# A change to a kernel

A Trainium2 kernel in Tile for eight cores. Each change is traced through the code before it is run; then its result is given, and at the end why.

## The inputs

From the reference program:

~~~python
D_MODEL = 1024
BATCH = 1
SEQ = 512
DEPTH = 2
GRID_W = 64
CTX_LEN = 256
HEAD_DIM = 64
FOURIER_GROUPS = 4
FOURIER_GROUP_DIM = 64
FOURIER_WIDTH = FOURIER_GROUPS * FOURIER_GROUP_DIM
RET_HEADS = 4
RET_DK = 64
RET_DV = 64
RET_QK_WIDTH = RET_HEADS * RET_DK
RET_WIDTH = RET_HEADS * RET_DV
RET_CHUNK = 128
ATT_HEADS = 8
ATT_KV_HEADS = 2
ATT_GROUP = ATT_HEADS // ATT_KV_HEADS
ATT_WIDTH = ATT_HEADS * HEAD_DIM
ATT_KV_WIDTH = ATT_KV_HEADS * HEAD_DIM
WINDOW = 128
ATT_BLOCK = 128
KEY_SPAN = ATT_BLOCK + 2 * WINDOW
D_MIX = FOURIER_WIDTH + RET_WIDTH + ATT_WIDTH
D_FF = 2816
N_MOD = 9
ROPE_BASE = 10000.0
ROPE_AXIS_PAIRS = HEAD_DIM // 4
NORM_EPS = 1e-6
NEG_INF = -1e30
IN_SIZES = (FOURIER_WIDTH, RET_QK_WIDTH, RET_QK_WIDTH, RET_WIDTH, RET_WIDTH, ATT_WIDTH, ATT_KV_WIDTH, ATT_KV_WIDTH)
IN_OFFSETS = tuple(int(o) for o in np.cumsum(IN_SIZES)[:-1])
D_IN = int(sum(IN_SIZES))
kernel_name = 'hybrid_fourier_retention_swa_macaron_dit'
def setup_float32(seed: int = 0) -> dict:
    key = jax.random.key(0)
    ks = jax.random.split(key, 16)
    nrm = jax.random.normal
    f32 = jnp.float32
    x = nrm(ks[0], (BATCH, SEQ, D_MODEL), f32)
    c = nrm(ks[1], (BATCH, D_MODEL), f32)
    ctx = nrm(ks[2], (BATCH, CTX_LEN, D_MODEL), f32)
    c_ctx = nrm(ks[3], (D_MODEL,), f32)
    norm_w = 1.0 + 0.05 * nrm(ks[4], (DEPTH, 3, D_MODEL), f32)
    w_ada = nrm(ks[5], (DEPTH, D_MODEL, N_MOD * D_MODEL), f32) * (0.5 * D_MODEL ** -0.5)
    b_ada = 0.02 * nrm(ks[6], (DEPTH, N_MOD * D_MODEL), f32)
    ffn_w_in = nrm(ks[7], (DEPTH, 2, D_MODEL, 2 * D_FF), f32) * (D_MODEL ** -0.5)
    ffn_w_out = nrm(ks[8], (DEPTH, 2, D_FF, D_MODEL), f32) * (D_FF ** -0.5)
    w_in = nrm(ks[9], (DEPTH, D_MODEL, D_IN), f32) * (D_MODEL ** -0.5)
    w_o = nrm(ks[10], (DEPTH, D_MIX, D_MODEL), f32) * (D_MIX ** -0.5)
    base_logit = jnp.asarray(np.log(2.0 ** (5.0 + np.arange(RET_HEADS)) - 1.0).astype(np.float32))
    ret_decay = base_logit[None, None, :] + 0.1 * nrm(ks[11], (DEPTH, 2, RET_HEADS), f32)
    ret_gn_w = 1.0 + 0.05 * nrm(ks[12], (DEPTH, RET_WIDTH), f32)
    attn_sink = 0.5 * nrm(ks[13], (DEPTH, ATT_HEADS), f32)
    final_norm_w = 1.0 + 0.05 * nrm(ks[14], (D_MODEL,), f32)
    return {'x': x, 'c': c, 'ctx': ctx, 'c_ctx': c_ctx, 'norm_w': norm_w, 'w_ada': w_ada, 'b_ada': b_ada,
            'ffn_w_in': ffn_w_in, 'ffn_w_out': ffn_w_out, 'w_in': w_in, 'w_o': w_o, 'ret_decay': ret_decay,
            'ret_gn_w': ret_gn_w, 'attn_sink': attn_sink, 'final_norm_w': final_norm_w}
def setup_float32(seed=0):
    import zlib
    import numpy as np
    out = dict(_drawn_inputs(seed))
    spreads = {}
    factors = {'ret_gn_w': 8.0, 'attn_sink': 44.893}
    for name, (base, spread) in spreads.items():
        noise = np.random.default_rng([zlib.crc32(name.encode()), seed]).standard_normal(out[name].shape)
        drawn = base * np.exp(spread * noise) if base else spread * noise
        out[name] = jnp.asarray(drawn.astype(out[name].dtype))
    for name, factor in factors.items():
        out[name] = (out[name] * factor).astype(out[name].dtype)
    return out
def setup_inputs():
    return {k: jnp.asarray(v).astype(jnp.bfloat16) for k, v in setup_float32(0).items()}
~~~

## The kernel

This version passes the check below. Parts that the changes do not touch are left out, as marked.

~~~python
import contextlib
import numpy as np
import ml_dtypes
from concourse import mybir, bass
from concourse.kernels.custom_comms.mesh import (
    tile_mesh_allgather_device,
    tile_mesh_einops_device,
)
BF = mybir.dt.bfloat16
F32 = mybir.dt.float32
I32 = mybir.dt.int32
ALU = mybir.AluOpType
ACT = mybir.ActivationFunctionType
AX = mybir.AxisListType
GROUP = [list(range(8))]
D_FF = 2816
FS = D_FF // 8
FT = [(0, 128), (128, 128), (256, 96)]
EPS = 1e-6
NEG = -1e30
RS_C = (0.37494554, -1.2510608, 1.8761166)
def input_shard_spec():
    return {}
def _tables():
# ... lines 25 to 41 left out
    t["cos"] = np.tile(np.cos(ang), (2, 1)).astype(b)
    t["sin"] = np.tile(np.sin(ang), (2, 1)).astype(b)
# ... lines 44 to 55 left out
    t["chan"] = np.tile(cs.reshape(128, 64), (4, 1)).astype(b)
# ... lines 57 to 65 left out
def kernel(tc, ins, outs):
    nc = tc.nc
    pid = nc.sync.partition_id()
    tabs = {k: nc.inline_tensor(v, name="tb_" + k) for k, v in _tables().items()}
    T = 32
    N = 256
    with contextlib.ExitStack() as es:
        P = lambda name, bufs=1, **kw: es.enter_context(tc.tile_pool(name=name, bufs=bufs, **kw))
        cst = P("cst")
        wp = P("wp")
        hp = P("hp")
        xp = P("xp")
        wk = P("wk", 1)
# ... lines 79 to 81 left out
        E = mybir.EngineType
        es.enter_context(tc.manual_schedule(engines={E.PE, E.DVE, E.Activation, E.SP}))
        last = {}
        def psum(shape, dt=F32):
            return pp.tile(shape, dt, tag="ps", name="ps")
        def mm(out, lhsT, rhs, start, stop):
            last["pe"] = nc.tensor.matmul(out, lhsT=lhsT, rhs=rhs, start=start, stop=stop)
            return last["pe"]
        slow = []
        def bleed(n=1):
            while n > 0 and slow:
                n -= 1
                for g in list(slow):
                    if next(g, slow) is slow:
                        slow.remove(g)
        def settle():
            while slow:
                bleed()
        class Woven:
            def __getattr__(self, name):
                op = getattr(nc.vector, name)
                def call(*a, **k):
                    r = op(*a, **k)
                    bleed()
                    return r
                return call
        V = Woven()
        def sync_after(inst, on):
            tc.add_manual_dep(
                inst.ins,
                on.ins.name,
                mybir.DependencyInfo(mybir.DependencyClass.Sync, mybir.DependencyReason.DATA),
                reason="pace",
            )
        def load(t, src):
            return nc.sync.dma_start(out=t, in_=src)
        def load2(t, src):
            return nc.scalar.dma_start(out=t, in_=src)
        queue = []
        def later(cost, t, src):
            queue.append((cost, t, src))
        def mark(name):
            queue.append(name)
        def pop():
            item = queue.pop(0)
            if isinstance(item, str):
                return 0.0
            cost, t, src = item
            if callable(t):
                t, src = t()
            sync_after(load(t, src), last["pe"])
            return cost
        debt = [0.0]
        def tick(budget=0.6):
            debt[0] += budget
            while queue and debt[0] > 0:
                debt[0] -= pop()
        def need(name):
            while name in queue:
                pop()
        dec = cst.tile([128, 4], BF, name="dec")
        rows = cst.tile([56, 128], BF, name="rows")
        rows2 = cst.tile([15, 128], BF, name="rows2")
        rows1 = cst.tile([19, 128], BF, name="rows1")
        r128 = lambda ap: ap.rearrange("(a b) -> a b", b=128)
        load2(rows1[0:8, :], r128(ins["c"][0]))
        load2(rows1[8:16, :], r128(ins["c_ctx"]))
        ident = cst.tile([128, 128], BF, name="ident")
        load2(ident[:], tabs["ident"][:, :])
        load2(rows[0:48, :], ins["norm_w"].rearrange("l n (a b) -> (l n a) b", b=128))
        load2(rows[48:56, :], r128(ins["final_norm_w"]))
        ada_groups = [(0, 0, 3, None), (0, 3, 6, 0), (1, 0, 3, 6), (1, 3, 3, 9), (1, 6, 3, 12)]
        wada = {}
        def ada_parts(gi):
            l, i0, n, r0 = ada_groups[gi]
            src = ins["w_ada"][l].rearrange("(k p) f -> p k f", p=128)[:, :, bass.ds(pid * (n * 128) + i0 * 1024, n * 128)]
            step = 4 if gi == 0 else 6 // n
            out = []
            for k in range(0, 8, step):
                def part(k=k):
                    if k == 0:
                        wada[gi] = wp.tile([128, 8, n * 128], BF, tag=("wada3", "wada6", "wada3", "wada6", "wada3")[gi], name="wada")
                    return wada[gi][:, k : k + step, :], src[:, k : k + step, :]
                out.append((0.6, part, None))
            return out
        load(rows1[16:19, :], r128(ins["b_ada"][0, bass.ds(pid * 384, 384)]))
        for c, f, _ in ada_parts(0):
            load(*f())
        xin = cst.tile([96, 1024], BF, name="xin")
        load(xin[64:96, :], ins["ctx"][0, bass.ds(pid * 32, 32), :])
        load(xin[0:32, :], ins["x"][0, bass.ds(pid * 32, 32), :])
        load(xin[32:64, :], ins["x"][0, bass.ds(pid * 32 + 256, 32), :])
        w1 = {}
        w2 = {}
        def ffn_parts(l, i):
            src = ins["ffn_w_in"][l, i].rearrange("(k p) f -> p k f", p=128)
            out = []
            for gu in range(2):
                for k in range(0, 8, 2):
                    def half(gu=gu, k=k):
                        if gu == 0 and k == 0:
                            w1[l, i] = wp.tile([128, 8, 2, FS], BF, tag="w1", name="w1", bufs=2)
                        return w1[l, i][:, k : k + 2, gu, :], src[:, k : k + 2, bass.ds(pid * FS + gu * D_FF, FS)]
                    out.append((0.55, half, None))
            for f, (o, n) in enumerate(FT):
                def part(f=f, o=o, n=n):
                    if f == 0:
                        w2[l, i] = wp.tile([128, 3, 1024], BF, tag="w2", name="w2", bufs=2)
                    return w2[l, i][0:n, f, :], ins["ffn_w_out"][l, i, bass.ds(pid * FS + o, n), :]
                out.append((0.8, part, None))
            return out
        wm = {}
        wo = {}
        def mix_parts(l):
            src = ins["w_in"][l].rearrange("(k p) f -> p k f", p=128)
            hd = pid // 2
            kv = pid // 4
            out = []
            for o, n, off in (
                (0, 64, pid * 64 + 1280),
                (64, 64, hd * 64 + 256),
                (128, 64, kv * 64 + 1792),
                (192, 64, hd * 64 + 512),
                (256, 64, hd * 64),
                (320, 32, pid * 32 + 1024),
                (352, 64, kv * 64 + 1920),
                (416, 32, pid * 32 + 768),
                (448, 32, hd * 128 + 800 - pid * 32),
            ):
                def part(o=o, n=n, off=off):
                    if o == 0:
                        wm[l] = wp.tile([128, 8, 480], BF, tag="wm", name="wm")
                    return wm[l][:, :, o : o + n], src[:, :, bass.ds(off, n)]
                out.append((0.75 if n == 64 else 0.45, part, None))
            for o, n, off in ((0, 64, pid * 64 + 512), (64, 32, pid * 32), (96, 32, pid * 32 + 256)):
                def part(o=o, n=n, off=off):
                    if o == 0:
                        wo[l] = wp.tile([128, 1024], BF, tag="wo", name="wo")
                    return wo[l][o : o + n, :], ins["w_o"][l, bass.ds(off, n), :]
                out.append((0.4 if n == 64 else 0.2, part, None))
            return out
        w00 = ffn_parts(0, 0)
        for c_, f, _ in w00[:4]:
            load(*f())
        load(
            dec[:].rearrange("p (a b) -> p a b", b=1),
            ins["ret_decay"].rearrange("l d h -> (l d) h")[:, bass.ds(pid // 2, 1)].partition_broadcast(128),
        )
        load(rows2[0:6, :], r128(ins["b_ada"][0, bass.ds(pid * 768 + 3072, 768)]))
        load(rows2[6:9, :], r128(ins["b_ada"][1, bass.ds(pid * 384, 384)]))
        load(rows2[9:12, :], r128(ins["b_ada"][1, bass.ds(pid * 384 + 3072, 384)]))
        load(rows2[12:15, :], r128(ins["b_ada"][1, bass.ds(pid * 384 + 6144, 384)]))
        tbl = {}
        def table(cost, name, src=None, shape=None, dt=BF):
            src = tabs[name][:, :] if src is None else src
            t = cst.tile(shape or [128, 128], dt, name="t_" + name)
            tbl[name] = t
            later(cost, t[:], src)
            return t
        ones = cst.tile([128, 128], BF, name="ones")
        nc.vector.memset(ones[:], 1.0)
        inv_d = cst.tile([128, 128], BF, name="inv_d")
        nc.vector.memset(inv_d[:], 1.0 / 1024)
        eps_hi = cst.tile([1, 96], BF, name="eps_hi")
        eps_lo = cst.tile([1, 96], BF, name="eps_lo")
        hi = float(np.float32(EPS).astype(ml_dtypes.bfloat16))
        nc.vector.memset(eps_hi[:], hi)
        nc.vector.memset(eps_lo[:], EPS - hi)
        dist = cst.tile([128, 1152], F32, name="dist")
        nc.gpsimd.iota(
            dist[:], pattern=[[1, 1152]], base=-384, channel_multiplier=-1, allow_small_or_imprecise_dtypes=True
        )
        cols1 = cst.tile([128, 19], F32, name="cols1")
        cth = cst.tile([128, 16], F32, name="cth")
        cond = cst.tile([128, 16], BF, name="cond")
        pst = psum([128, 19], BF)
        nc.tensor.transpose(pst[:], rows1[:], ident[0:19, 0:19])
        nc.vector.tensor_copy(cols1[:], pst[:])
        nc.scalar.activation(out=cth[:], in_=cols1[:, 0:16], func=ACT.Tanh, scale=0.5)
        dfw = cst.tile([128, 896], F32, name="dfw")
        drv = cst.tile([128, 896], F32, name="drv")
        d0 = dist[:, 0:896]
        nc.vector.tensor_scalar(out=dfw[:], in0=d0, scalar1=0.0, scalar2=1e30, op0=ALU.is_lt, op1=ALU.mult)
        nc.vector.tensor_scalar(out=cth[:], in0=cth[:], scalar1=0.5, scalar2=0.5, op0=ALU.mult, op1=ALU.add)
        nc.vector.tensor_tensor(out=cond[:], in0=cth[:], in1=cols1[:, 0:16], op=ALU.mult)
        nc.vector.tensor_scalar(out=drv[:], in0=d0, scalar1=0.0, scalar2=1e30, op0=ALU.is_gt, op1=ALU.mult)
        nc.vector.tensor_tensor(out=dfw[:], in0=dfw[:], in1=d0, op=ALU.max)
        nc.vector.scalar_tensor_tensor(out=drv[:], in0=d0, scalar=-1.0, in1=drv[:], op0=ALU.mult, op1=ALU.max)
        condv = cond[:].rearrange("p (c k) -> p k c", c=2)
        lg = cst.tile([128, 4], F32, name="lg")
        lgt = cst.tile([128, 4], F32, name="lgt")
        lga = cst.tile([128, 4], F32, name="lga")
        lg768 = cst.tile([128, 4], F32, name="lg768")
        nlg = cst.tile([128, 4], F32, name="nlg")
        cols = cst.tile([128, 56], F32, name="cols")
        cols2 = cst.tile([128, 15], F32, name="cols2")
        def log_decay_a():
            nc.scalar.activation(out=lga[:], in_=dec[:], func=ACT.Abs)
            nc.scalar.activation(out=lga[:], in_=lga[:], func=ACT.Exp, scale=-1.0)
        def log_decay_b():
            nc.scalar.activation(out=lga[:], in_=lga[:], func=ACT.Ln, bias=1.0)
            nc.scalar.activation(out=lgt[:], in_=lga[:], func=ACT.Tanh)
            p = psum([128, 15], BF)
            nc.tensor.transpose(p[:], rows2[:], ident[0:15, 0:15])
            nc.vector.tensor_copy(cols2[:], p[:])
            nc.vector.tensor_scalar(out=lgt[:], in0=dec[:], scalar1=0.0, scalar2=None, op0=ALU.min)
            nc.vector.tensor_tensor(out=lg[:], in0=lgt[:], in1=lga[:], op=ALU.subtract)
            nc.vector.tensor_scalar(out=lg[:], in0=lg[:], scalar1=-1e-20, scalar2=None, op0=ALU.min)
            nc.vector.tensor_scalar(out=lg768[:], in0=lg[:], scalar1=768.0, scalar2=None, op0=ALU.mult)
            nc.vector.tensor_scalar(out=nlg[:], in0=lg[:], scalar1=-1.0, scalar2=None, op0=ALU.mult)
        mods = {}
        def ada(gi):
            l, i0, n, r0 = ada_groups[gi]
            pm_ = psum([128, n, 2])
            for j in range(n):
                for k in range(8):
                    mm(pm_[:, j, :], wada[gi][:, k, j * 128 : (j + 1) * 128], condv[:, k, :], k == 0, k == 7)
            own = cst.tile([128, n, 2], F32, name="modown%d" % gi)
            own_i = nc.vector.tensor_tensor(
                out=own[:], in0=pm_[:], in1=(cols1[:, 16:19] if r0 is None else cols2[:, r0 : r0 + n]).unsqueeze(2).to_broadcast([128, n, 2]), op=ALU.add
            )
            allm = cst.tile([128, 8, n * 2], F32, name="modall%d" % gi)
            tile_mesh_allgather_device(
                tc, allm[:], own[:].rearrange("p a b -> p (a b)"), "R p f -> S p R f", replica_groups=GROUP
            )
            mv = allm[:].rearrange("p r (a c) -> p (r a) c", c=2)
            return own_i, (l, i0, n, mv)
        def ada_finish(state):
            l, i0, n, mv = state
            for i in range(n):
                src = mv[:, i * 8 : (i + 1) * 8, :].rearrange("p k c -> p c k")
                t = cst.tile([128, 2, 8], F32, name="mod%d_%d" % (l, i0 + i))
                kind = (i0 + i) % 3
                nrm = (i0 + i) // 3
                if kind == 1:
                    wv = cols[:, (l * 3 + nrm) * 8 : (l * 3 + nrm) * 8 + 8].unsqueeze(1).to_broadcast([128, 2, 8])
                    nc.vector.scalar_tensor_tensor(out=t[:], in0=src, scalar=1.0, in1=wv, op0=ALU.add, op1=ALU.mult)
                elif kind == 2 and nrm != 1:
                    nc.vector.tensor_scalar(out=t[:], in0=src, scalar1=0.25, scalar2=None, op0=ALU.mult)
                else:
                    nc.vector.tensor_copy(t[:], src)
                mods[l, i0 + i] = t
        CH = []
        for n_, (name, ci) in enumerate((("a", 0), ("b", 0), ("c", 1))):
            c = Obj()
            c.name, c.ci, c.slot = name, ci, n_
            c.h = hp.tile([128, 8, T], F32, name="h_" + name)
            CH.append(c)
        A, B, C = CH
        def load_h():
            sq = wk.tile([128, 8, 96], BF, tag="sq_all", name="sq")
            pxs = []
            for m0 in (0, 4):
                px = psum([128, 4, 96], BF)
                for m in range(4):
                    nc.tensor.transpose(px[:, m, :], xin[:, (m0 + m) * 128 : (m0 + m + 1) * 128], ident[0:96, 0:96])
                nc.scalar.activation(out=sq[:, m0 : m0 + 4, :], in_=px[:], func=ACT.Square)
                pxs.append(px)
            def keep():
                for m0, px in zip((0, 4), pxs):
                    for c in (C, A, B):
                        V.tensor_copy(c.h[:, m0 : m0 + 4, :], px[:, :, c.slot * 32 : c.slot * 32 + 32])
            return sq, keep
        def rsqrt_steps(v, y, shape, tag):
            yc = wk.tile(shape, F32, tag="nc" + tag, name="nc")
            t = wk.tile(shape, F32, tag="nt" + tag, name="nt")
            nc.vector.tensor_scalar(
                out=t[:].bitcast(I32), in0=v.bitcast(I32), scalar1=1, scalar2=-1, op0=ALU.arith_shift_right, op1=ALU.bitwise_xor
            )
            yield
            nc.vector.tensor_scalar(
                out=y.bitcast(I32), in0=t[:].bitcast(I32), scalar1=0x5F3759E0, scalar2=None, op0=ALU.add
            )
            yield
            nc.vector.tensor_tensor(out=t[:], in0=v, in1=y, op=ALU.mult)
            nc.vector.tensor_scalar(out=yc[:], in0=y, scalar1=RS_C[0], scalar2=None, op0=ALU.mult)
            yield
            nc.vector.tensor_tensor(out=t[:], in0=t[:], in1=y, op=ALU.mult)
            yield
            nc.vector.scalar_tensor_tensor(
                out=t[:], in0=t[:], scalar=RS_C[1] / RS_C[0], in1=t[:], op0=ALU.add, op1=ALU.mult
            )
            yield
            nc.vector.scalar_tensor_tensor(
                out=y, in0=t[:], scalar=RS_C[2] / RS_C[0], in1=yc[:], op0=ALU.add, op1=ALU.mult
            )
            yield
        def new_y(shape, tag):
            return wk.tile(shape, F32, tag="ny" + tag, name="ny")
        def square(c):
            sq = wk.tile([128, 8, T], BF, tag="sq" + c.name, name="sq")
            nc.scalar.activation(out=sq[:], in_=c.h[:], func=ACT.Square)
            return sq
        def mean_square(ps, sq):
            for m in range(8):
                mm(ps, inv_d[:], sq[:, m, :], m == 0, False)
            mm(ps, ones[0:1, :], eps_hi[:, 0 : ps.shape[1]], False, False)
            mm(ps, ones[0:1, :], eps_lo[:, 0 : ps.shape[1]], False, True)
        def modulate(c, l, nrm, ha, y):
            if ha is None:
                ha = wk.tile([128, 8, T], F32, tag="ha" + c.name, name="ha")
                a = mods[l, 3 * nrm + 1][:, c.ci, :].unsqueeze(2).to_broadcast([128, 8, T])
                nc.vector.tensor_tensor(out=ha[:], in0=c.h[:], in1=a, op=ALU.mult)
            s = mods[l, 3 * nrm][:, c.ci, :].unsqueeze(2).to_broadcast([128, 8, T])
            nc.vector.tensor_tensor(
                out=ha[:], in0=ha[:], in1=y.unsqueeze(1).to_broadcast([128, 8, T]), op=ALU.mult
            )
            xh = xp.tile([128, 8, T], BF, tag="xh" + c.name, name="xh")
            i = nc.vector.tensor_tensor(out=xh[:], in0=ha[:], in1=s, op=ALU.add)
            X = xp.tile([128, 8, 8 * T], BF, tag="X" + c.name, name="X")
            tile_mesh_allgather_device(
                tc, X[:], xh[:].rearrange("p a b -> p (a b)"), "R p f -> S p R f", replica_groups=GROUP, stream="ag"
            )
            c.X = X[:].rearrange("p r (k t) -> p k r t", k=8)
            return i
        def scatter(c, part):
            c.red = []
            for n, p in enumerate(part):
                w = 8 * T // len(part)
                red = xp.tile([128, w], BF, tag="red%d%s" % (n, c.name), name="red")
                reduce_scatter(red, p, n)
                c.red.append(red)
        def reduce_scatter(red, p, n):
            tile_mesh_einops_device(
                tc,
                red[:],
                p[:].rearrange("p s m t -> p s (m t)"),
                reduce="R p S f -> S p f",
                op=ALU.add,
                replica_groups=GROUP,
                stream="rs%d" % n if n else None,
            )
        def update(c):
            k = 8 // len(c.red)
            for n, red in enumerate(c.red):
                hv = c.h[:, n * k : n * k + k, :]
                nc.vector.tensor_tensor(out=hv, in0=hv, in1=red[:].rearrange("p (m t) -> p m t", m=k), op=ALU.add)
        state = {}
        def link_steps(c, l, nrm):
# ... lines 421 to 424 left out
            ha = wk.tile([128, 8, T], F32, tag="ha" + c.name, name="ha")
# ... lines 426 to 434 left out
            yield
        def ph1(c, l, nrm):
            state[c.name] = g = link_steps(c, l, nrm)
            next(g)
            next(g)
        def ph2(c, l, nrm):
            for _ in state.pop(c.name):
                pass
        evac_n = [0]
        def evac(out, in_, scale=None, act=None):
            if act is None:
                evac_n[0] += 1
                act = evac_n[0] % 2
            if act:
                return nc.scalar.activation(out=out, in_=in_, func=ACT.Copy, scale=1.0 if scale is None else scale)
            if scale is None:
                return nc.vector.tensor_copy(out, in_)
            return nc.vector.tensor_scalar(out=out, in0=in_, scalar1=scale, scalar2=None, op0=ALU.mult)
        def evac_part(c, part, po, m, l, mod, dve=(1, 4, 6)):
            g = mods[l, mod][:, c.ci, m : m + 1]
            k = 8 // len(part)
            evac(part[m // k][:, :, m % k, :], po.rearrange("p (s t) -> p s t", s=8), g, act=m not in dve)
        def new_part(c, n=1):
            return [xp.tile([128, 8, 8 // n, T], BF, tag="part%s%d%d" % (c.name, n, x), name="part") for x in range(n)]
        def ffn(c, l, i, mod, pieces=1, dve=(), early=False):
            acts = []
            for f, (o, n) in enumerate(FT):
                pg = psum([128, N])
                pu = psum([128, N])
                th = wk.tile([128, N], F32, tag="th", bufs=2, name="th")
                for k in range(8):
                    mm(pg[0:n, :], w1[l, i][:, k, 0, o : o + n], c.X[:, k], k == 0, k == 7)
                if early and f == 0:
                    yield
                nc.scalar.activation(out=th[0:n, :], in_=pg[0:n, :], func=ACT.Tanh, scale=0.5)
                sg = wk.tile([128, N], F32, tag="sg", bufs=2, name="sg")
                V.scalar_tensor_tensor(
                    out=sg[0:n, :], in0=th[0:n, :], scalar=1.0, in1=pg[0:n, :], op0=ALU.add, op1=ALU.mult
                )
                for k in range(8):
                    mm(pu[0:n, :], w1[l, i][:, k, 1, o : o + n], c.X[:, k], k == 0, k == 7)
                a = wk.tile([128, N], BF, tag="act%d" % f, bufs=2, name="act")
                V.tensor_tensor(out=a[0:n, :], in0=sg[0:n, :], in1=pu[0:n, :], op=ALU.mult)
                acts.append(a)
                yield
            part = new_part(c, pieces)
            def down(po, m, fs):
                for f in fs:
                    n = FT[f][1]
                    mm(po, w2[l, i][0:n, f, m * 128 : (m + 1) * 128], acts[f][0:n, :], f == 0, f == 2)
            po = [psum([128, N]) for _ in range(3)]
            for m in range(3):
                down(po[m][:], m, (0, 1))
            for m in range(3):
                down(po[m][:], m, (2,))
                evac_part(c, part, po[m][:], m, l, mod, dve)
            yield
            for m in range(3, 8):
                po = psum([128, N])
                down(po[:], m, (0, 1, 2))
                evac_part(c, part, po[:], m, l, mod, dve)
                if m in (5, 7):
                    yield
            scatter(c, part)
        def holder(nt, name):
            o = Obj()
            o.name, o.nt, o.N = name, nt, nt * 128
            return o
        def open_mix(o, l, need_out):
            o.V = wk.tile([128, o.nt, 128], BF, tag="V" + o.name, name="V")
            o.K = wk.tile([128, o.N], BF, tag="K" + o.name, name="K")
            if need_out:
                o.Q = wk.tile([128, o.N], BF, tag="Q" + o.name, name="Q")
                o.f = wk.tile([64, o.N], BF, tag="f" + o.name, name="f")
                o.gate = wk.tile([32, o.N], F32, tag="gt" + o.name, name="gt")
                o.Y = wk.tile([128, o.N], BF, tag="Y" + o.name, name="Y")
        def tileproj(c, l, c0, n):
            p = psum([128, N])
            for k in range(8):
                mm(p[0:n, :], wm[l][:, k, c0 : c0 + n], c.X[:, k], k == 0, k == 7)
            return p
        def qk(c, o, off, l, nm):
# ... lines 517 to 523 left out
            raw = wk.tile([128, N], BF, tag="raw" + nm, name="raw")
            nc.scalar.activation(out=raw[:], in_=p[:], func=ACT.Copy, scale=sc)
            def rotate():
                p2 = psum([128, N])
                mm(p2[:], tbl["perm"][:], raw[:], True, True)
                t1 = wk.tile([128, N], BF, tag="rp1", bufs=2, name="rp1")
                t2 = wk.tile([128, N], BF, tag="rp2", bufs=2, name="rp2")
                V.tensor_tensor(out=t1[:], in0=raw[:], in1=tbl["cos"][:, cs], op=ALU.mult)
                V.tensor_tensor(out=t2[:], in0=p2[:], in1=tbl["sin"][:, cs], op=ALU.mult)
                V.tensor_tensor(out=dst[:, cs], in0=t1[:], in1=t2[:], op=ALU.add)
            return rotate
        def values(c, o, off, l):
            p = tileproj(c, l, 352, 128)
            vt = wk.tile([128, N], BF, tag="vt", bufs=2, name="vt")
            nc.scalar.copy(out=vt[:], in_=p[:])
            def turn():
                pv = psum([128, 2, 128], BF)
                for tt in range(2):
                    nc.tensor.transpose(pv[:, tt, :], vt[:, tt * 128 : (tt + 1) * 128], ident[:])
                nc.scalar.copy(out=o.V[:, off // 128 : off // 128 + 2, :], in_=pv[:])
            return turn
        def fgate(c, o, off, l):
            cs = slice(off, off + N)
            p = tileproj(c, l, 256, 96)
            nc.scalar.copy(out=o.f[:, cs], in_=p[0:64, :])
            th = wk.tile([32, N], F32, tag="gth", name="gth")
            nc.scalar.activation(out=th[:], in_=p[64:96, :], func=ACT.Tanh, scale=0.5)
            def gate():
                V.scalar_tensor_tensor(
                    out=o.gate[:, cs], in0=th[:], scalar=1.0, in1=p[64:96, :], op0=ALU.add, op1=ALU.mult
                )
            return gate
        def four_chan(o):
            nt = o.nt
            pa = psum([128, nt, 64])
            for tt in range(nt):
                mm(pa[:, tt, :], o.f[:, tt * 128 : (tt + 1) * 128], tbl["chan"][:], True, True)
            o.a = wk.tile([128, nt, 64], BF, tag="fa" + o.name, name="fa")
            nc.scalar.copy(out=o.a[:], in_=pa[:])
        def four_seq(o, lo, hi):
            n, nt = o.N, o.nt
            py = psum([32, hi - lo])
            for tt in range(nt):
                mm(py[:], o.a[:, tt, 0:32], tbl["c%d" % n][:, tt, lo:hi], tt == 0, False)
                mm(py[:], o.a[:, tt, 32:64], tbl["s%d" % n][:, tt, lo:hi], False, tt == nt - 1)
            nc.scalar.copy(out=o.Y[64:96, lo:hi], in_=py[:])
        def ret_mm(q, half, tiles, l):
# ... lines 571 to 574 left out
            def decay():
                for x, (kg, j) in enumerate(tiles):
                    W, u = (wlat[l], 384 - 128 * j) if kg is q else (wctx[l], 128 - 128 * j)
                    u += half * n
                    key = (kg.name, j)
                    if key not in q.sds:
                        q.sds[key] = wk.tile([128, 512], BF, tag="sd%d" % len(q.sds), name="sd"), kg, j
                    sd = q.sds[key][0]
                    V.tensor_tensor(out=sd[:, half * n : half * n + n], in0=ps[:, x, :], in1=W[:, u : u + n], op=ALU.mult)
            return decay
        def ret_out(q, tiles):
# ... lines 586 to 592 left out
            def steps():
                tag = q.name + str(tiles[0])
                st = wk.tile([128, nt, 6], F32, tag="bst" + tag, name="bst")
                mv = wk.tile([128, nt, 2], F32, tag="bmv" + tag, name="bmv")
                v = wk.tile([128, nt], F32, tag="gv" + tag, name="gv")
                on = wk.tile([128, nt, 32], BF, tag="on" + tag, name="on")
# ... lines 599 to 635 left out
        def att_s(q, cx, b, l):
# ... lines 637 to 639 left out
            ps = pb.tile([128, 1024], F32, tag="big", name="big")
# ... lines 641 to 652 left out
            mm(ps[:, 512:768], qs, cx.K[0:64, :], True, True)
            mm(ps[:, 768:769], ones[0:1, :], sinkr[0:1, l : l + 1], True, True)
            tiles += [(512 + 128 * j, cx, j) for j in range(cx.nt)]
            o.tiles = tiles
            nm = wk.tile([128, 1], F32, tag="nm", bufs=3, name="nm")
            V.tensor_reduce(out=nm[:], in_=ps[:, off:769], axis=AX.X, op=ALU.max, negate=True)
            o.pr = wk.tile([128, 776], BF, tag="pr", bufs=3, name="pr")
            o.den = wk.tile([128, 1], F32, tag="den", bufs=3, name="den")
            nc.scalar.activation(out=o.pr[:, off:769], in_=ps[:, off:769], func=ACT.Exp, bias=nm[:], accum_out=o.den[:])
            return o
        def att_p(o):
            V.reciprocal(o.den[:], o.den[:])
            dg = wk.tile([128, 128], BF, tag="dg", bufs=2, name="dg")
            V.tensor_scalar(out=dg[:], in0=ident[:], scalar1=o.den[:], scalar2=None, op0=ALU.mult)
            nt = len(o.tiles)
            o.pt = wk.tile([128, 5, 128], BF, tag="pt", bufs=2, name="pt")
            for s in range(0, nt, 4):
                e = min(s + 4, nt)
                pz = psum([128, 4, 128])
                for n in range(s, e):
                    c0 = o.tiles[n][0]
                    mm(pz[:, n - s, :], o.pr[:, c0 : c0 + 128], dg[:], True, True)
                nc.scalar.copy(out=o.pt[:, s:e, :], in_=pz[:, 0 : e - s, :])
        py = {}
        def att_o(o):
            if o.b % 2 == 0:
                py[0] = py_.tile([64, 256], F32, tag="py", name="py")
            x = o.b % 2
            for n, (c0, kg, j) in enumerate(o.tiles):
                mm(py[0][:, x * 128 : x * 128 + 128], kg.V[:, j, 0:64], o.pt[:, n, :], n == 0, n == len(o.tiles) - 1)
            if x == 1:
                nc.scalar.copy(out=o.q.Y[0:64, (o.b - 1) * 128 : (o.b + 1) * 128], in_=py[0][:])
        def out_proj(c, Yv, l):
            part = new_part(c)
            for m in range(8):
                po = psum([128, N])
                mm(po[:], wo[l][:, m * 128 : (m + 1) * 128], Yv, True, True)
                evac_part(c, part, po[:], m, l, 5, dve=(1, 3, 6))
            scatter(c, part)
        order = [C, A, B]
        own_i, st0 = ada(0)
        sq, keep = load_h()
        ps = psum([128, 96])
        mean_square(ps[:], sq)
        pre = new_y([128, 96], "all")
        slow.append(rsqrt_steps(ps[:], pre[:], [128, 96], "all"))
        bleed()
        keep()
        p = psum([128, 56], BF)
        nc.tensor.transpose(p[:], rows[:], ident[0:56, 0:56])
        nc.vector.tensor_copy(cols[:], p[:])
        settle()
        log_decay_a()
        for c_, f, _ in w00[4:8]:
            sync_after(load(*f()), own_i)
        ada_finish(st0)
        marks = [modulate(c, 0, 0, None, pre[:, c.slot * 32 : c.slot * 32 + 32]) for c in order]
        log_decay_b()
        for c_, f, _ in w00[8:]:
            sync_after(load(*f()), marks[0])
        kk = lambda n: tabs[n][:, :].rearrange("(k p) f -> p k f", p=128)
        queue.extend(ada_parts(1))
        mark("ada1")
        table(0.2, "perm")
# ... lines 717 to 720 left out
        gnw_b = cst.tile([32, 2], BF, name="gnw_b")
        for l in range(2):
            later(0.1, gnw_b[:, l : l + 1], ins["ret_gn_w"][l, bass.ds(pid * 32, 32)].rearrange("(a b) -> a b", b=1))
        sinkr = cst.tile([1, 2], BF, name="sinkr")
        later(0.1, sinkr[:], ins["attn_sink"].rearrange("l h -> h l")[bass.ds(pid, 1), :])
        table(0.2, "mprev")
        table(0.2, "mnext")
        mark("att")
        table(0.1, "chan", src=tabs["chan"][bass.ds(pid * 64, 64), :], shape=[64, 64])
        for name in ("c512", "s512"):
            tbl[name] = cst.tile([128, 4, 512], BF, name="t_" + name)
# ... lines 732 to 737 left out
        for g, name in (
            (ffn_parts(0, 1), "ffn01"),
            (ada_parts(2), "ada2"),
            (ada_parts(3), "ada3"),
            (ffn_parts(1, 0), "ffn10"),
            (ada_parts(4), "ada4"),
            (mix_parts(1), "mix1"),
            (ffn_parts(1, 1), "ffn11"),
# ... lines 746 to 748 left out
        gnw = cst.tile([32, 2], F32, name="gnw")
        wlat = [cst.tile([128, 896], BF, name="wlat%d" % l) for l in range(2)]
        wctx = [cst.tile([128, 640], BF, name="wctx%d" % l) for l in range(2)]
        def decay_tables(l):
            f, r = lg[:, 2 * l : 2 * l + 1], lg[:, 2 * l + 1 : 2 * l + 2]
            a, b = wlat[l], wk.tile([128, 896], BF, tag="wtmp", name="wtmp")
            nc.scalar.activation(out=a[:], in_=dfw[:], func=ACT.Exp, scale=f)
            nc.scalar.activation(out=b[:], in_=drv[:], func=ACT.Exp, scale=r)
            yield
            nc.vector.tensor_tensor(out=a[:], in0=a[:], in1=b[:], op=ALU.add)
            a, b = wctx[l], wk.tile([128, 640], BF, tag="wtmp", name="wtmp")
            nc.scalar.activation(out=a[:], in_=dist[:, 512:1152], func=ACT.Exp, scale=f)
            nc.scalar.activation(
                out=b[:],
                in_=dist[:, 512:1152],
                func=ACT.Exp,
                scale=nlg[:, 2 * l + 1 : 2 * l + 2],
                bias=lg768[:, 2 * l + 1 : 2 * l + 2],
            )
            yield
            nc.vector.tensor_tensor(out=a[:], in0=a[:], in1=b[:], op=ALU.add)
            yield
        def run(gen, hooks=None, budget=0.6, start=0):
            hooks = hooks or {}
            for n, _ in enumerate(gen, start):
                tick(budget)
                for f in hooks.get(n, ()):
                    f()
        D = lambda f, *a: (lambda: f(*a))
        def link(c, l, nrm):
            return {2: [D(ph1, c, l, nrm)], 3: [D(ph2, c, l, nrm)]}
        def merge(*hs):
            out = {}
            for h in hs:
                for k, v in h.items():
                    out.setdefault(k, []).extend(v)
            return out
        tk = lambda b=1.0: tick(b)
        dt = [decay_tables(0), decay_tables(1)]
        nx = lambda k: lambda: next(dt[k], None)
        sts = []
        l = 0
        run(ffn(C, 0, 0, 2), {0: [nx(0)], 1: [nx(0)], 2: [nx(0)]}, budget=0.8)
        need("ada1")
        hooks = {0: [lambda: sts.append(ada(1)[1])], 2: [lambda: ada_finish(sts[0])]}
        run(ffn(A, 0, 0, 2), merge(hooks, {3: [D(ph1, C, 0, 1)], 4: [D(ph2, C, 0, 1)]}), budget=0.8)
        hooks = {0: [nx(1)], 1: [nx(1)], 2: [nx(1)]}
        run(ffn(B, 0, 0, 2), merge(hooks, link(A, 0, 1)), budget=0.8)
        def mixer(l, both):
            need("mix%d" % l)
            need("att")
            LO, CO = holder(4, "l"), holder(2, "c")
# ... lines 801 to 803 left out
            S = lambda q, b: att_s(q, CO, b, l)
# ... lines 805 to 811 left out
            if both:
                c0 = S(CO, 0)
                gate = fgate(C, CO, 0, l)
                tk()
                sc = ret_mm(CO, 0, [(CO, 0), (CO, 1)], l)
            rq = qk(A, LO, 0, l, "Q")
            tk()
            vC()
            if both:
                att_p(c0)
                c1 = S(CO, 1)
                gate()
                sc()
            rk = qk(A, LO, 0, l, "K")
            tk()
            rq()
            if both:
                att_o(c0)
                ret_out(CO, [0, 1])
                ph1(B, l, 1)
                slow.insert(0, state.pop(B.name))
            vA = values(A, LO, 0, l)
            tk()
# ... lines 835 to 943 left out
        gC = mixer(0, True)
        hooks = {1: [D(ph1, A, 0, 2)], 2: [D(ph2, A, 0, 2), D(need, "ada2"), lambda: sts.append(ada(2)[1])]}
        run(gC, merge(hooks, {4: [D(ph1, B, 0, 2)], 5: [D(ph2, B, 0, 2)]}), start=1)
        hooks = {0: [lambda: ada_finish(sts[1])], 1: [D(need, "ada3"), lambda: sts.append(ada(3)[1])]}
        run(ffn(A, 0, 1, 8), merge(hooks, link(C, 1, 0)))
        hooks = {0: [lambda: ada_finish(sts[2])]}
# ... lines 950 to 958 left out
        for c, tags in ((A, (("wada6", 1), ("wada3", 1))), (B, (("wm", 1), ("w1", 2)))):
            allo[c.slot] = [wp.tile([32, 8, 512], BF, tag=t, name="allo", bufs=b) for t, b in tags]
        def last_steps(c):
            k = 8 // len(c.red)
            sq = wk.tile([128, 8, T], BF, tag="sq" + c.name, name="sq")
            hb = xp.tile([128, 8, T], BF, tag="xh" + c.name, name="hb")
# ... lines 965 to 984 left out
            own = [xp.tile([32, 512], BF, tag="own%d" % x + c.name, name="own") for x in range(2)]
# ... lines 986 to 997 left out
        gA, gB = last_steps(A), last_steps(B)
        run(ffn(B, 1, 1, 8, pieces=2, dve=(1, 4, 6)), {3: [lambda: next(gA)], 5: [lambda: next(gA)]})
        next(gA, None)
        for _ in gB:
            pass
~~~

## The check

Each version is built for the chip and then run in the instruction-level simulator with its race detector on. The run must end, and the outputs must be finite and agree with the reference within bounds. A version can fail by a data race, a semaphore race, a deadlock, NaN or inf, wrong values, a read of memory that it has not written, or a refusal by the build. The simulator fills memory that was never written with NaN and refuses most reads of bytes that still belong to an earlier tile. Tile gives a tile its slot at its first write; tiles of one tag take their slots in the order in which the code first writes them, while other ready work may be reordered; a deadlock over slots is found when the kernel is built.

## Change 1, to the kernel above

~~~diff
--- before.py
+++ after.py
@@ -142,21 +142,43 @@
         dec = cst.tile([128, 4], BF, name="dec")
         rows = cst.tile([56, 128], BF, name="rows")
         rows2 = cst.tile([15, 128], BF, name="rows2")
-        rows1 = cst.tile([19, 128], BF, name="rows1")
+        rows1 = cst.tile([20, 128], BF, name="rows1")
         r128 = lambda ap: ap.rearrange("(a b) -> a b", b=128)
         load2(rows1[0:8, :], r128(ins["c"][0]))
         load2(rows1[8:16, :], r128(ins["c_ctx"]))
         ident = cst.tile([128, 128], BF, name="ident")
         load2(ident[:], tabs["ident"][:, :])
-        load2(rows[0:48, :], ins["norm_w"].rearrange("l n (a b) -> (l n a) b", b=128))
-        load2(rows[48:56, :], r128(ins["final_norm_w"]))
+        load(rows1[19:20, :], ins["norm_w"][0, 0:1, bass.ds(pid * 128, 128)])
+        load(rows1[16:19, :], ins["b_ada"][0, 0:3072].rearrange("(j f) -> j f", f=1024)[:, bass.ds(pid * 128, 128)])
+        xfull, xsl = {}, {}
+        def first_input(slot):
+            src = ins["ctx"][0, :, :] if slot == 2 else ins["x"][0, slot * 256 : slot * 256 + 256, :]
+            src = src.rearrange("(t p) f -> p t f", p=128)
+            xfull[slot] = wk.tile([128, 2, 1024], BF, tag="xfull", bufs=3, name="xfull")
+            xsl[slot] = cst.tile([128, 2, 128], BF, name="xsl%d" % slot)
+            return [
+                (xfull[slot][:, 0, :], src[:, 0, :]),
+                (xfull[slot][:, 1, :], src[:, 1, :]),
+                (xsl[slot][:], src[:, :, bass.ds(pid * 128, 128)]),
+            ]
+        for t, s in first_input(2):
+            load(t, s)
         ada_groups = [(0, 0, 3, None), (0, 3, 6, 0), (1, 0, 3, 6), (1, 3, 3, 9), (1, 6, 3, 12)]
         wada = {}
         def ada_parts(gi):
             l, i0, n, r0 = ada_groups[gi]
             src = ins["w_ada"][l].rearrange("(k p) f -> p k f", p=128)[:, :, bass.ds(pid * (n * 128) + i0 * 1024, n * 128)]
-            step = 4 if gi == 0 else 6 // n
+            step = 6 // n
             out = []
+            if gi == 0:
+                src = ins["w_ada"][l].rearrange("(k p) f -> p k f", p=128)
+                for j in range(3):
+                    def part(j=j):
+                        if j == 0:
+                            wada[gi] = wp.tile([128, 8, n * 128], BF, tag="wada3", name="wada")
+                        return wada[gi][:, :, j * 128 : j * 128 + 128], src[:, :, bass.ds(pid * 128 + j * 1024, 128)]
+                    out.append((0.6, part, None))
+                return out
             for k in range(0, 8, step):
                 def part(k=k):
                     if k == 0:
@@ -164,13 +186,9 @@
                     return wada[gi][:, k : k + step, :], src[:, k : k + step, :]
                 out.append((0.6, part, None))
             return out
-        load(rows1[16:19, :], r128(ins["b_ada"][0, bass.ds(pid * 384, 384)]))
-        for c, f, _ in ada_parts(0):
+        wada0 = ada_parts(0)
+        for c_, f, _ in wada0[:2]:
             load(*f())
-        xin = cst.tile([96, 1024], BF, name="xin")
-        load(xin[64:96, :], ins["ctx"][0, bass.ds(pid * 32, 32), :])
-        load(xin[0:32, :], ins["x"][0, bass.ds(pid * 32, 32), :])
-        load(xin[32:64, :], ins["x"][0, bass.ds(pid * 32 + 256, 32), :])
         w1 = {}
         w2 = {}
         def ffn_parts(l, i):
@@ -221,12 +239,13 @@
                 out.append((0.4 if n == 64 else 0.2, part, None))
             return out
         w00 = ffn_parts(0, 0)
-        for c_, f, _ in w00[:4]:
-            load(*f())
         load(
             dec[:].rearrange("p (a b) -> p a b", b=1),
             ins["ret_decay"].rearrange("l d h -> (l d) h")[:, bass.ds(pid // 2, 1)].partition_broadcast(128),
         )
+        load(*wada0[2][1]())
+        for c_, f, _ in w00[:4]:
+            load(*f())
         load(rows2[0:6, :], r128(ins["b_ada"][0, bass.ds(pid * 768 + 3072, 768)]))
         load(rows2[6:9, :], r128(ins["b_ada"][1, bass.ds(pid * 384, 384)]))
         load(rows2[9:12, :], r128(ins["b_ada"][1, bass.ds(pid * 384 + 3072, 384)]))
@@ -251,22 +270,15 @@
         nc.gpsimd.iota(
             dist[:], pattern=[[1, 1152]], base=-384, channel_multiplier=-1, allow_small_or_imprecise_dtypes=True
         )
-        cols1 = cst.tile([128, 19], F32, name="cols1")
+        cols1 = cst.tile([128, 20], F32, name="cols1")
         cth = cst.tile([128, 16], F32, name="cth")
         cond = cst.tile([128, 16], BF, name="cond")
-        pst = psum([128, 19], BF)
-        nc.tensor.transpose(pst[:], rows1[:], ident[0:19, 0:19])
+        pst = psum([128, 20], BF)
+        nc.tensor.transpose(pst[:], rows1[:], ident[0:20, 0:20])
         nc.vector.tensor_copy(cols1[:], pst[:])
         nc.scalar.activation(out=cth[:], in_=cols1[:, 0:16], func=ACT.Tanh, scale=0.5)
-        dfw = cst.tile([128, 896], F32, name="dfw")
-        drv = cst.tile([128, 896], F32, name="drv")
-        d0 = dist[:, 0:896]
-        nc.vector.tensor_scalar(out=dfw[:], in0=d0, scalar1=0.0, scalar2=1e30, op0=ALU.is_lt, op1=ALU.mult)
         nc.vector.tensor_scalar(out=cth[:], in0=cth[:], scalar1=0.5, scalar2=0.5, op0=ALU.mult, op1=ALU.add)
         nc.vector.tensor_tensor(out=cond[:], in0=cth[:], in1=cols1[:, 0:16], op=ALU.mult)
-        nc.vector.tensor_scalar(out=drv[:], in0=d0, scalar1=0.0, scalar2=1e30, op0=ALU.is_gt, op1=ALU.mult)
-        nc.vector.tensor_tensor(out=dfw[:], in0=dfw[:], in1=d0, op=ALU.max)
-        nc.vector.scalar_tensor_tensor(out=drv[:], in0=d0, scalar=-1.0, in1=drv[:], op0=ALU.mult, op1=ALU.max)
         condv = cond[:].rearrange("p (c k) -> p k c", c=2)
         lg = cst.tile([128, 4], F32, name="lg")
         lgt = cst.tile([128, 4], F32, name="lgt")
@@ -275,6 +287,14 @@
         nlg = cst.tile([128, 4], F32, name="nlg")
         cols = cst.tile([128, 56], F32, name="cols")
         cols2 = cst.tile([128, 15], F32, name="cols2")
+        dfw = cst.tile([128, 896], F32, name="dfw")
+        drv = cst.tile([128, 896], F32, name="drv")
+        def distances():
+            d0 = dist[:, 0:896]
+            nc.vector.tensor_scalar(out=dfw[:], in0=d0, scalar1=0.0, scalar2=1e30, op0=ALU.is_lt, op1=ALU.mult)
+            nc.vector.tensor_scalar(out=drv[:], in0=d0, scalar1=0.0, scalar2=1e30, op0=ALU.is_gt, op1=ALU.mult)
+            nc.vector.tensor_tensor(out=dfw[:], in0=dfw[:], in1=d0, op=ALU.max)
+            nc.vector.scalar_tensor_tensor(out=drv[:], in0=d0, scalar=-1.0, in1=drv[:], op0=ALU.mult, op1=ALU.max)
         def log_decay_a():
             nc.scalar.activation(out=lga[:], in_=dec[:], func=ACT.Abs)
             nc.scalar.activation(out=lga[:], in_=lga[:], func=ACT.Exp, scale=-1.0)
@@ -304,6 +324,8 @@
             tile_mesh_allgather_device(
                 tc, allm[:], own[:].rearrange("p a b -> p (a b)"), "R p f -> S p R f", replica_groups=GROUP
             )
+            if gi == 0:
+                return own, own_i, allm[:].rearrange("p r (a c) -> p a c r", c=2)
             mv = allm[:].rearrange("p r (a c) -> p (r a) c", c=2)
             return own_i, (l, i0, n, mv)
         def ada_finish(state):
@@ -329,19 +351,17 @@
             CH.append(c)
         A, B, C = CH
         def load_h():
-            sq = wk.tile([128, 8, 96], BF, tag="sq_all", name="sq")
             pxs = []
             for m0 in (0, 4):
                 px = psum([128, 4, 96], BF)
                 for m in range(4):
                     nc.tensor.transpose(px[:, m, :], xin[:, (m0 + m) * 128 : (m0 + m + 1) * 128], ident[0:96, 0:96])
-                nc.scalar.activation(out=sq[:, m0 : m0 + 4, :], in_=px[:], func=ACT.Square)
                 pxs.append(px)
             def keep():
                 for m0, px in zip((0, 4), pxs):
                     for c in (C, A, B):
                         V.tensor_copy(c.h[:, m0 : m0 + 4, :], px[:, :, c.slot * 32 : c.slot * 32 + 32])
-            return sq, keep
+            return None, keep
         def rsqrt_steps(v, y, shape, tag):
             yc = wk.tile(shape, F32, tag="nc" + tag, name="nc")
             t = wk.tile(shape, F32, tag="nt" + tag, name="nt")
@@ -689,27 +709,78 @@
                 mm(po[:], wo[l][:, m * 128 : (m + 1) * 128], Yv, True, True)
                 evac_part(c, part, po[:], m, l, 5, dve=(1, 3, 6))
             scatter(c, part)
-        order = [C, A, B]
-        own_i, st0 = ada(0)
-        sq, keep = load_h()
-        ps = psum([128, 96])
-        mean_square(ps[:], sq)
-        pre = new_y([128, 96], "all")
-        slow.append(rsqrt_steps(ps[:], pre[:], [128, 96], "all"))
-        bleed()
-        keep()
-        p = psum([128, 56], BF)
-        nc.tensor.transpose(p[:], rows[:], ident[0:56, 0:56])
-        nc.vector.tensor_copy(cols[:], p[:])
-        settle()
-        log_decay_a()
+        def first_norm(c):
+            xf, xs = xfull[c.slot], xsl[c.slot]
+            v = wk.tile([128, 2], F32, tag="fv", bufs=2, name="fv")
+            junk = [wk.tile([128, 1024], BF, tag="junk%d" % t, name="junk") for t in range(2)]
+            nc.scalar.activation(out=junk[0][:], in_=xf[:, 0, :], func=ACT.Square, scale=1 / 32, accum_out=v[:, 0:1])
+            nc.scalar.activation(out=junk[1][:], in_=xf[:, 1, :], func=ACT.Square, scale=1 / 32, accum_out=v[:, 1:2])
+            yield
+            nc.vector.tensor_scalar(out=v[:], in0=v[:], scalar1=EPS, scalar2=None, op0=ALU.add)
+            y = new_y([128, 2], "first")
+            for _ in rsqrt_steps(v[:], y[:], [128, 2], "first"):
+                yield
+            sc = wk.tile([128, 2, 128], BF, tag="fsc", bufs=2, name="fsc")
+            for t in range(2):
+                nc.vector.tensor_scalar(out=sc[:, t, :], in0=xs[:, t, :], scalar1=y[:, t : t + 1], scalar2=None, op0=ALU.mult)
+            yield
+            pt = psum([128, 2, 128], BF)
+            for t in range(2):
+                nc.tensor.transpose(pt[:, t, :], sc[:, t, :], ident[:])
+            yield
+            xh = xp.tile([128, 256], BF, tag="xh" + c.name, name="xh")
+            c.first = nc.vector.tensor_scalar(
+                out=xh[:],
+                in0=pt[:].rearrange("p a b -> p (a b)"),
+                scalar1=a_own[:, c.ci : c.ci + 1],
+                scalar2=own0[:, 0, c.ci : c.ci + 1],
+                op0=ALU.mult,
+                op1=ALU.add,
+            )
+            X = xp.tile([128, 8, 256], BF, tag="X" + c.name, name="X")
+            tile_mesh_allgather_device(tc, X[:], xh[:], "R p f -> S p R f", replica_groups=GROUP, stream="ag")
+            c.X = X[:]
+            yield
+        def finish(g):
+            for _ in g:
+                pass
+        gC = first_norm(C)
+        next(gC)
+        own0, own_i, mod0 = ada(0)
+        a_own = cst.tile([128, 2], F32, name="a_own")
+        for _ in range(9):
+            next(gC)
+        nc.vector.tensor_scalar(
+            out=a_own[:], in0=own0[:, 1, :], scalar1=1.0, scalar2=cols1[:, 19:20], op0=ALU.add, op1=ALU.mult
+        )
+        finish(gC)
         for c_, f, _ in w00[4:8]:
             sync_after(load(*f()), own_i)
-        ada_finish(st0)
-        marks = [modulate(c, 0, 0, None, pre[:, c.slot * 32 : c.slot * 32 + 32]) for c in order]
+        for t, s in first_input(0):
+            sync_after(load(t, s), own_i)
+        xin = cst.tile([96, 1024], BF, name="xin")
+        for c_, f, _ in w00[8:]:
+            sync_after(load(*f()), C.first)
+        for t, s in first_input(1):
+            sync_after(load(t, s), C.first)
+        sync_after(load(xin[64:96, :], ins["ctx"][0, bass.ds(pid * 32, 32), :]), C.first)
+        load(xin[0:32, :], ins["x"][0, bass.ds(pid * 32, 32), :])
+        load(xin[32:64, :], ins["x"][0, bass.ds(pid * 32 + 256, 32), :])
+        load(rows[0:48, :], ins["norm_w"].rearrange("l n (a b) -> (l n a) b", b=128))
+        load(rows[48:56, :], r128(ins["final_norm_w"]))
+        log_decay_a()
         log_decay_b()
-        for c_, f, _ in w00[8:]:
-            sync_after(load(*f()), marks[0])
+        distances()
+        def first_rest():
+            _, keep = load_h()
+            keep()
+            p = psum([128, 56], BF)
+            nc.tensor.transpose(p[:], rows[:], ident[0:56, 0:56])
+            nc.vector.tensor_copy(cols[:], p[:])
+        def first_gate():
+            t = cst.tile([128, 2, 8], F32, name="mod0_2")
+            nc.vector.tensor_scalar(out=t[:], in0=mod0[:, 2], scalar1=0.25, scalar2=None, op0=ALU.mult)
+            mods[0, 2] = t
         kk = lambda n: tabs[n][:, :].rearrange("(k p) f -> p k f", p=128)
         queue.extend(ada_parts(1))
         mark("ada1")
@@ -788,11 +859,21 @@
         nx = lambda k: lambda: next(dt[k], None)
         sts = []
         l = 0
-        run(ffn(C, 0, 0, 2), {0: [nx(0)], 1: [nx(0)], 2: [nx(0)]}, budget=0.8)
+        gA, gB = first_norm(A), first_norm(B)
+        run(
+            ffn(C, 0, 0, 2),
+            {0: [lambda: next(gA), lambda: finish(gA)], 1: [first_gate]},
+            budget=0.4,
+        )
         need("ada1")
-        hooks = {0: [lambda: sts.append(ada(1)[1])], 2: [lambda: ada_finish(sts[0])]}
-        run(ffn(A, 0, 0, 2), merge(hooks, {3: [D(ph1, C, 0, 1)], 4: [D(ph2, C, 0, 1)]}), budget=0.8)
-        hooks = {0: [nx(1)], 1: [nx(1)], 2: [nx(1)]}
+        hooks = {
+            0: [lambda: next(gB), lambda: finish(gB)],
+            1: [first_rest, lambda: sts.append(ada(1)[1])],
+            3: [lambda: ada_finish(sts[0]), D(ph1, C, 0, 1)],
+            4: [D(ph2, C, 0, 1)],
+        }
+        run(ffn(A, 0, 0, 2), hooks, budget=0.8)
+        hooks = {0: [nx(0), nx(0), nx(0)], 1: [nx(1), nx(1)], 5: [nx(1)]}
         run(ffn(B, 0, 0, 2), merge(hooks, link(A, 0, 1)), budget=0.8)
         def mixer(l, both):
             need("mix%d" % l)
~~~

### Trace

1. The hunks, in order.
   - Load block: `rows1` grows to 20 rows. Row 19 is `norm_w`, and rows 16:19 become strided `b_ada` rows. `first_input` adds `xfull` (wk, 3 slots) and `xsl` (cst). `load(rows[...])` moves later.
   - `ada_parts(0)`: three column blocks of 128, same tag `wada3`, same shape [128, 8, 384].
   - Load order: `dec` and the third `wada0` part move; the old `xin` loads move.
   - `cols1` and `pst` become 20 columns; the `dfw`/`drv` arithmetic moves into `distances()`.
   - `ada`: for `gi == 0` it returns `own, own_i`, and a view of `allm`.
   - `load_h`: the squares are removed.
   - New generator `first_norm`, driver lines with `a_own`, then `first_rest` and `first_gate`.
   - Hooks of the three first FFN runs.

2. `rows1`. The writers are `rows1[0:8]`, `rows1[8:16]`, `rows1[16:19]` and `rows1[19:20]`, 20 rows in all. The transpose reads `rows1[:]` with `ident[0:20, 0:20]` into 20 bf16 columns. The PSUM page of the Trainium skill says a 2-byte transpose writes pairs, an odd count zeroing the following half-word; 20 is even, so every pair is whole. `b_ada[0, 0:3072]` viewed as [3, 1024] and cut at `pid * 128` gives row j = bias of modulation j, channels pid*128 to pid*128+127. Closed.

3. Does `ada(0)` still match its bias? Part j loads source columns `pid * 128 + j * 1024` into `wada[0][:, :, j*128 : j*128+128]`. `pm_[:, j, :]` therefore holds modulation j for the core's own 128 channels, and `cols1[:, 16:19]` is the bias for j = 0, 1, 2. All three parts are loaded before `ada(0)` is called: `wada0[:2]`, then `load(*wada0[2][1]())`. The view `"p r (a c) -> p a c r"` at a=2 is [128, 2, 8], channel r*128+p, the shape `first_gate` writes. Consistent.

4. `first_norm` arithmetic. `Square` with `scale=1 / 32` summed over 1024 channels gives sum(x²)/1024, one token per partition, written by `accum_out` to a column of `v`. EPS is added, then the reciprocal root. `sc` is [128 tokens, 2, 128 own channels]. The transpose gives channels on partitions and 256 tokens in order. The gathered `X` is [128, 8, 256], so `c.X[:, k]` is channel chunk k over tokens 0..255; the earlier view also put token r*32+t in that place. Operands `a_own[:, c.ci : c.ci + 1]` and `own0[:, 0, c.ci : c.ci + 1]` are both fp32 [128, 1] scalars, which the vector engine page requires to share a dtype. Legal.

5. Who writes `a_own` before it is read? The driver is:
   `next(gC)`; `own0, own_i, mod0 = ada(0)`; `a_own = cst.tile(...)`; `for _ in range(9): next(gC)`; then the `tensor_scalar(out=a_own[:], ...)`; then `finish(gC)`.
   The generator has to be counted by its yields. `rsqrt_steps` yields after the shift, after the magic add, after the v·y and yc pair, after t·y, after the first `scalar_tensor_tensor`, and after the second: 6.
   `first_norm` yields once after the two activations (Y1), 6 times inside `for _ in rsqrt_steps(...)` (Y2 to Y7), after `sc` (Y8), after the two transposes (Y9), and after the gather (Y10).

6. Hand run of the nine trips. The lone `next(gC)` stops at Y1. Trip 1: EPS add and shift, stop at Y2. Trip 2: magic add, Y3. Trip 3: the product and `yc`, Y4. Trip 4: Y5. Trip 5: Y6. Trip 6: last root step, Y7. Trip 7: the inner loop is exhausted, both `sc` writes run, Y8. Trip 8: `pt` and two transposes, Y9. Trip 9 resumes after Y9, and so emits
   `c.first = nc.vector.tensor_scalar(out=xh[:], ..., scalar1=a_own[:, c.ci : c.ci + 1], ...)`, the `X` tile and the all-gather, and stops at Y10.
   Eight trips would have stopped in front of that instruction; nine run through it.

7. Could something else rescue the order? The Python name `a_own` exists by then, so tracing does not stop on a name error. The only write of `a_own` is the line after the loop. `finish(gC)` then only meets the end of the generator. Dependencies are recorded as instructions are traced, so the later write is ordered after this read (write after read), never before it. `a_own` has its own name in `cst`, so no earlier write of that tile exists. For context C (`ci` = 1), column 1 is read while unwritten. Under a slot-at-first-write rule, the tile does not even have its slot at that read. This happens on every schedule and every core.

8. What is the visible form? The read is of a tile with no earlier write. It is either rejected as such, or returns the NaN fill, which would go into `xh`, through the gather, and into the whole context stream. Both come from the same fault; the first is the direct description.

9. For A and B the same generators start from `run(ffn(C, ...))` hooks, after the `a_own` write, so those two streams read it properly.

10. `own0` at the same instruction: `ada(0)` wrote `own` before trip 1, so `scalar2` is good. Only `scalar1` is at fault.

11. Remaining places. `mods[0, 2]` is set by `first_gate` at hook 1 of C's FFN; the first `evac_part` comes after the third f-yield, so it is set in time. `cols` and `c.h` are written by `first_rest` at hook 1 of A's FFN, ahead of `ada_finish(sts[0])` and `ph1` of C at hook 3. `dfw`/`drv` are written by `distances()` before `nx(0)` in B's run. `decay_tables` has 3 yields, matched by three nexts for each table. `xfull` has three slots for three tiles.

12. `xin` is written by three DMAs issued after `C.first`, in program order before `first_rest` reads it. The removed `sq_all` had no other reader. The bodies of `link_steps`, `mixer` and `last_steps` are partly left out; the finding does not rest on them.

13. Weighing. The trip count of nine puts the modulate instruction of the context stream ahead of the only write of its scale operand, certain on every schedule. Nothing earlier in the trace fails. The forecast is a read of memory never written, with NaN on the way as the nearest alternative form.

Verdict before the run: it reads memory that it has not written, or goes out of bounds (chance of passing: 4 in 100).

### Result

The version read memory that it had not written, or went out of bounds.

~~~text
concourse.bass_interp.WorkerFailure: Worker process crashed during simulation: 1 (exit code 1), 2 (exit code 1), 3 (exit code 1), 4 (exit code 1), 5 (exit code 1), 7 (exit code 1), 8 (exit code 1)
Worker 1 raised RuntimeError: Attempt to read data for sbuf tensor a_own_222 (id: 40) accessed memory that's uninitialized
(The other workers' errors are in this exception's `raised`, and on stderr.)
~~~

## Trying a fix

Steps 5 to 7 found this fault: `a_own_222` in worker 1's message is `a_own`, read as `scalar1` during the ninth `next(gC)`, before its only write. Eight trips keep the early work; `finish(gC)` then emits the read. A and B start after the write.

~~~diff
--- before.py
+++ after.py
@@ -749,5 +749,5 @@
         own0, own_i, mod0 = ada(0)
         a_own = cst.tile([128, 2], F32, name="a_own")
-        for _ in range(9):
+        for _ in range(8):
             next(gC)
         nc.vector.tensor_scalar(
~~~

After eight trips the generator stands behind both transposes. The write of `a_own` comes next, and `finish(gC)` emits its reader, the gather and `C.first` before any `sync_after` names it. PSUM tile `pt` stays live across only one more vector instruction. The remaining risk is a second fault hidden by the early stop: values, slots or a race in the moved loads and hooks, of which the trace found none. Chance of passing: 87 in 100.

The patched version passed the check.

The patched version passed: in the simulator the early steps, the moved loads and the hooks ran together, none tested alone, and it was not run on a chip. The patch cures the fault; the transposes still precede the write of `a_own`, and the change is kept whole. "The ninth `next(gC)`" is the loop's ninth; with the one before `ada(0)`, it is the tenth call.

## Why change 1 failed

The deciding rule is that dependencies follow the order in which the code writes the instructions, so a write traced later cannot feed an earlier read. Before the change, `ada_finish(st0)` filled `mods` before `modulate` read them.

A chip would be harmed too: by the code, the context stream would be scaled by whatever bytes lay in SBUF, with wrong values into the gather (not run).

The trace in hindsight. Steps 5 and 6 decided it: ten yields, one spent before the loop, so trip 9 crosses the `xh` instruction; the recount agrees. Step 7 rightly excluded another writer. Step 8 left open whether the read is refused or shows as NaN; the message settles that it is refused. Step 9 is false in one detail: only the generator of A starts from the hooks of `run(ffn(C, ...))`, while `next(gB)` stands in the hooks of `run(ffn(A, 0, 0, 2), hooks, budget=0.8)`. Its conclusion holds, since both runs come after the write of `a_own`. Step 12 names left-out bodies but rests nothing on them. The pass of the patched version fits the conclusions of steps 2 to 4 and 9 to 11, which found no other fault.

To carry over. When a generator is advanced a fixed number of times so that a write can be placed between its steps, count every yield, nested ones and the earlier `next` included, and check on which side of the write the first reader is emitted.
